# A change to a kernel

A Trainium2 kernel in raw Bass. Each change is traced through the code before it is run; then its result is given, and at the end why.

## The inputs

From the reference program:

~~~python
D_MODEL = 1024
BATCH = 1
SEQ = 512
DEPTH = 1
DEC_BATCH = 1
DEC_SEQ = 64
PAST_LEN = 128
CHUNK = 64
D_MIX = D_MODEL
D_A = D_MIX // 2
DK_A = 128
DV_A = 128
H_A = D_A // DV_A
A_CONV = 4
D_B = D_MIX // 4
B_BLOCKS = 4
B_BW = D_B // B_BLOCKS
B_CONV = 4
RG_C = 8.0
D_C = D_MIX - D_A - D_B
H_C = 4
DK_C = D_C // H_C
DV_C = D_C // H_C
N_MEM = 256
MEM_HEADS = 4
MEM_HEAD_DIM = D_MODEL // MEM_HEADS
D_FF = 2816
FFN_CONV = 3
RMS_EPS = 1e-6
IN_SIZES = (3 * D_A, D_A, H_A, H_A, D_B, D_B, H_C * DK_C, H_C * DK_C, D_C, D_C)
N_IN = sum(IN_SIZES)
kernel_name = "hybrid_gdn_rglru_hgrn2_stream_step"
~~~

The reference program's inputs, by name, type and shape:

~~~text
x_prompt: float32 [1, 512, 1024]
x_sample: float32 [1, 64, 1024]
cache_mem_k: float32 [1, 1, 256, 4, 256]
cache_mem_v: float32 [1, 1, 256, 4, 256]
state_a_conv: float32 [1, 1, 3, 1536]
state_a_S: float32 [1, 1, 4, 128, 128]
state_b_conv: float32 [1, 1, 3, 256]
state_b_h: float32 [1, 1, 256]
state_c_S: float32 [1, 1, 4, 64, 64]
state_ffn_conv: float32 [1, 1, 2, 5632]
mem_prompt: float32 [1, 256, 1024]
norm_mix: float32 [1, 1024]
w_in: float32 [1, 1024, 3592]
a_conv_w: float32 [1, 4, 1536]
a_A_log: float32 [1, 4]
a_dt_bias: float32 [1, 4]
a_norm: float32 [1, 128]
b_conv_w: float32 [1, 4, 256]
b_conv_b: float32 [1, 256]
b_w_r: float32 [1, 4, 64, 64]
b_b_r: float32 [1, 256]
b_w_i: float32 [1, 4, 64, 64]
b_b_i: float32 [1, 256]
b_lambda: float32 [1, 256]
c_lb_logits: float32 [1, 256]
c_norm: float32 [1, 64]
w_out: float32 [1, 1024, 1024]
norm_attn: float32 [1, 1024]
norm_mem: float32 [1, 1024]
w_q: float32 [1, 1024, 1024]
w_k: float32 [1, 1024, 1024]
w_v: float32 [1, 1024, 1024]
w_o: float32 [1, 1024, 1024]
norm_ffn: float32 [1, 1024]
w_up: float32 [1, 1024, 5632]
ffn_conv_w: float32 [1, 3, 5632]
ffn_conv_b: float32 [1, 5632]
w_down: float32 [1, 2816, 1024]
norm_final: float32 [1024]
~~~

## The kernel

This version passes the check below. Parts that the changes do not touch are left out, as marked.

~~~python
from contextlib import ExitStack
import concourse.bass as bass
from concourse import mybir
F32 = mybir.dt.float32
F32R = mybir.dt.float32r
U32 = mybir.dt.uint32
ALU = mybir.AluOpType
ACT = mybir.ActivationFunctionType
AX_X = mybir.AxisListType.X
P = 128
D = 1024
KC = D // P
# ... lines 13 to 25 left out
TILES = 5
LEVELS = 7
class Steps:
    def __init__(self, sem, rounds):
        self.sem, self.value, self.made = sem, {}, 0
        for r, names in rounds:
            for name in names:
                assert (r, name) not in self.value
                self.value[(r, name)] = len(self.value) + 1
    def at(self, r, name):
        return self.sem, self.value[(r, name)]
    def did(self, r, name):
        self.made += 1
        assert self.value[(r, name)] == self.made, (r, name)
        return self.sem, 1
# ... lines 41 to 53 left out
    for kind in ("b_x", "b_gate", "c_q", "c_f", "c_i"):
# ... lines 55 to 63 left out
OUTS = outputs_of_products()
G_OF = {o: g for g, o in enumerate(OUTS)}
# ... lines 66 to 77 left out
PAIR = {}
for _g, (_kind, _i) in enumerate(OUTS):
    PAIR[_g] = 0 if _kind in ("z", "c_g") else _g % 2 if _g < G_OF[("w_out", 0)] else (_g - G_OF[("w_out", 0)]) % 2
PREV = {g: max([x for x in range(g) if PAIR[x] == PAIR[g]], default=None) for g in PAIR}
# ... lines 82 to 86 left out
def hg_phases(c):
# ... lines 88 to 90 left out
    return out + ["kd", "kdt", "o", "ss", "on"]
def schedule():
# ... lines 93 to 97 left out
    def upto(kind, i):
        n = G_OF[(kind, i)] + 1
        part = [x for x in prod if x < n]
        del prod[:len(part)]
        return [y for g in part for y in parts(g) + [("post", g)]]
    def with_norm(s, kind):
        got = upto(kind, 0)
# ... lines 105 to 123 stand in the diff
    seq = [(c, ph) for c in range(TILES) for ph in gdn_phases(c)]
    hg = [(c, ph) for c in range(TILES) for ph in hg_phases(c)]
    lag = 1
    total, h, f = len(seq) + lag, 0, 0
    for i in range(total):
        for p, at in ((0, i), (2, 0), (1, i - lag)):
# ... lines 130 to 137 left out
            if 0 <= at < len(seq):
                c, ph = seq[at]
                if ph == "o" and c:
                    out.append(("gdn", c - 1, p, "oz"))
                out.append(("gdn", c, p, ph))
                if ph == f"T{levels_of(c) - 1}" and c < TILES - 1:
                    out.append(("gdn", c + 1, p, "diag"))
                if at == len(seq) - 1:
                    out += [("gdn", c, p, "oz")] + ([("mo", 0), ("mo", 1)] + wo[2:4] if p == 0 else [])
            if f < len(fill) and f * FILL_STEPS < (2 * i + p + 1) * len(fill):
                out.append(fill[f])
                f += 1
    out += [("hg", TILES - 1, "oz"), ("mo", 6), ("mo", 7)] + wo[4:6] + [("mo", 2), ("mo", 3)] + wo[6:8] + [("mix_out",)]
# ... lines 151 to 160 stand in the diff
            out += [("kt", i - 4)]
    out += [("norm", 1)]
    for i in range(8):
        got, h = upto("w_q", i), (i - 2) // 2
        if i == 1:
            got = [("kt", j) for j in range(4, 8)] + got
        if i >= 2:
            a, b = [[("s", "exp"), ("norm",)], [("pt",), ("pv",)]][i % 2]
            got = got[:2] + [("att", h, x) for x in a] + got[2:6] + [("att", h, x) for x in b] + got[6:]
# ... lines 170 to 176 stand in the diff
    out += [("split", 2, i) for i in range(8)] + with_norm(2, "up_gate")
    out += upto("up_val", NF - 1)
    for i in range(8):
        out += upto("down", i) + [("y", i - 1)] * (i > 0) + [("square", 3, i), ("y_weights", i)] + [("ends",)] * (i == 1)
# ... lines 181 to 186 left out
def build(nc, x_prompt, x_sample, cache_mem_k, cache_mem_v, state_a_conv, state_a_S, state_b_conv, state_b_h, state_c_S,
# ... lines 188 to 193 left out
    with ctx:
        def sb(name, shape, dt=F32, into=ctx):
            return into.enter_context(nc.sbuf_tensor("t_" + name, shape, dt))
        def sem(name):
            return ctx.enter_context(nc.semaphore(name))
# ... lines 199 to 240 left out
        hK = sb("hK", [P, 2, P], into=mix_ctx)
# ... lines 242 to 246 left out
        hQ, att = (xbT[:].rearrange("p a b -> p (a b)")[:, i * 512:(i + 1) * 512].rearrange("p (a b i) -> p a b i", a=2, b=2)
# ... lines 248 to 273 left out
        tail_f = sb("tail_f", [P, 2, 2, 44], into=ffn_ctx)
        ffn_ctx.close()
        pg = [ctx.enter_context(nc.psum_tensor(f"pg{i}", [P, 2, 512], F32)) for i in range(2)]
        pm = ctx.enter_context(nc.psum_tensor("pm", [P, 4, 512], F32))
        A, B, C, DD = (pm[:, i, :] for i in range(4))
# ... lines 279 to 284 stand in the diff
        def Tp(i, p):
            return heads(tmp[:, i, :])[:, 2 * p:2 * p + 2, :]
        def heads(ap):
            return ap.rearrange("p (h i) -> p h i", h=HEADS)
        def cols(v, n):
# ... lines 290 to 304 left out
        w_high = sem("w_high")
        w_low = sem("w_low")
        slot_done = sem("slot_done")
        SCHED = schedule()
        names = {
# ... lines 310 to 318 stand in the diff
        }
        order = {}
        for key, rounds in names.items():
            order[key] = Steps(sem(key), rounds)
        start_pe, start_dve, start_act, feed_act, feed_dve, norm_pe, norm_act = (order[k] for k in (
            "start_pe", "start_dve", "start_act", "feed_act", "feed_dve", "norm_pe", "norm_act"))
        def post_dve_names(kind, i):
            taps = [f"tap{j}" for j in range(CONV.get(kind, 0))]
            return ((["zero"] if (kind, i) == ("up_gate", 0) else []) + ["evac"] + (["state", "tail"] if kind in CONV else []) + taps + (["prod"] if kind == "up_val" else []))
        post_dve = Steps(sem("post_dve"), [(g, post_dve_names(*OUTS[g])) for g in range(len(OUTS))])
        post_act = Steps(sem("post_act"), [(g, {"qkv": ["silu"], "c_q": ["silu"], "b_gate": ["gelu"], "up_gate": ["silu"],
                                                "up_val": ["hi"], "z": ["silu"], "c_g": ["silu"], "c_f": ["sig"]}.get(OUTS[g][0], [])) for g in range(len(OUTS))])
        post_pool = Steps(sem("post_pool"), [(G_OF[("up_val", f)], ["lo"]) for f in range(NF)])
        gate_pe = Steps(sem("gate_pe"), [(0, ["turn", "gl"])])
        gate_dve = Steps(sem("gate_dve"), [(0, ["clear", "rows", "rows4", "arg", "pos", "neg", "g0", "g", "gc", "gl", "kd", "be"])])
        gate_act = Steps(sem("gate_act"), [(0, ["beta", "eA", "exp", "ln", "egc", "ekd"])])
# ... lines 335 to 337 left out
        rg_act = Steps(sem("rg_act"), [(0, ["exp", "ln"])] + [(1 + i, ["r", "i"]) for i in range(2)] + [
            (4 + i, ["a", "th"]) for i in range(2)] + [(6, ["mult"])])
        l2_pe = Steps(sem("l2_pe"), [(i, ["ss"]) for i in range(8)])
        l2_act = Steps(sem("l2_act"), [x for i in range(1, 12) for x in [(i - 3, ["ln"])] * (0 <= i - 3 < 8) + [(i - 1, ["sq"])] * (i - 1 < 8)] + [
# ... lines 342 to 351 left out
        gdn_act = [Steps(sem(f"gdn_act{p}"), [(c, ["gbe", "PT", "egb", "X0"] + per_level(c, "T", "T") + [
            "vn", "o", "osq", "ln", "exp"]) for c in range(TILES)]) for p in range(2)]
# ... lines 354 to 359 left out
        hg_dve = Steps(sem("hg_dve"), [(c, ["q0", "dk1", "dq1"] + [
            x for l in range(1, levels_of(c) + 1) for x in [f"qa{l}", f"qb{l}", f"att{l - 1}"] + (
                [f"dk{l + 1}", f"dq{l + 1}"] if l < levels_of(c) else [f"att{l}"])] + [
            "S00", "S10", "S01", "S11", "on"]) for c in range(TILES)])
        hg_act = Steps(sem("hg_act"), [(c, ["v0", "v1"] + [f"E{l}" for l in range(1, levels_of(c) + 1)] + [
            "ek0", "ek1", "eq", "eb", "kdt", "o", "osq", "ln", "exp"]) for c in range(TILES)])
        hg_pool = Steps(sem("hg_pool"), [(c, ["k0"] + [f"k{l}" for l in range(1, levels_of(c) + 1)] + ["kd", "qe"]) for c in range(TILES)])
        mo_pe = Steps(sem("mo_pe"), [(0, ["st"])])
# ... lines 368 to 374 stand in the diff
        at_pe = Steps(sem("at_pe"), [(h, ["s", "t", "pv"]) for h in range(HEADS)])
        at_dve = Steps(sem("at_dve"), [(0, ["clear"])] + [(h, ["max", "max4", "nmax", "rec", "norm", "norm4", "o0", "o1", "os"])
                                                         for h in range(HEADS)])
        at_act = Steps(sem("at_act"), [(h, [f"exp{c}" for c in range(TILES)] + ["pt0", "pt1", "pts"]) for h in range(HEADS)])
        ho_act = Steps(sem("ho_act"), [(j, ["hi"]) for j in range(8)])
        ho_dve = Steps(sem("ho_dve"), [(j, ["lo"]) for j in range(8)])
        y_dve = Steps(sem("y_dve"), [(k, ["w"]) for k in range(KC)] + [(KC, [f"y{c}" for c in (0, 2, 4)])])
        y_pe = Steps(sem("y_pe"), [(k, ["t"]) for k in range(KC)])
        y_act = Steps(sem("y_act"), [(k, ["y", "y4"]) for k in range(KC)] + [(KC, ["ln", "exp", "y1", "y3"])])
# ... lines 384 to 387 left out
        G_WOUT, G_WK, G_WQ, G_WO, G_UP, G_DOWN = (G_OF[(k, 0)] for k in ("w_out", "w_k", "w_q", "w_o", "up_gate", "down"))
        G_LAST_IN = G_WOUT - 1
# ... lines 390 to 408 left out
        def _(sp):
# ... lines 410 to 431 left out
            for n in range(len(SLOTS)):
# ... lines 433 to 445 left out
                if OUTS[g] == ("w_q", 0):
                    sp.wait_ge(*mem_pe.at(KC - 1, "t"))
                    sp.wait_ge(*mem_act.at(0, "sq1"))
# ... lines 449 to 456 left out
        def _(pe):
            def mm(out, lhsT, rhs, start=True, stop=True):
                return pe.matmul(out, lhsT, rhs, start=start, stop=stop)
            def part(g, n, k):
                kind, i = OUTS[g]
                ps = pg[PAIR[g]]
# ... lines 463 to 465 left out
                if begins:
                    if PREV[g] is None:
                        pe.wait_ge(*start_dve.at(0, "mix"))
                    else:
                        pe.wait_ge(*post_dve.at(PREV[g], "evac"))
                    if g == G_WK:
                        pe.wait_ge(*mem_dve.at(KC - 1, "lo"))
# ... lines 473 to 478 stand in the diff
                    pe.wait_ge(w_low, n + 1)
                if kind in ("w_k", "w_v"):
                    wh, wl = (w[:, n % HL, :].rearrange("p (k n) -> p k n", k=4) for w in (WH, WL))
                    for t in range(2):
                        o = ps[:, t, 0:N_MEM]
                        mh, ml = (m[:, 4 * j + k, t * P:(t + 1) * P] for m in (memH, memL))
                        mm(o, mh, wh[:, k, :], begins, False)
                        mm(o, mh, wl[:, k, :], False, False)
                        q = mm(o, ml, wh[:, k, :], False, ends)
                else:
                    wh, wl = (w[:, n % HL, :].rearrange("p (k n) -> p k n", k=KC) for w in (WH, WL))
                    xh, xl = (FH, FL) if kind == "down" else (XH, XL)
                    kk = OUT_ORDER[k] if g == G_WOUT else 8 * j + k
                    if g in (0, G_UP):
                        pe.wait_ge(*feed_dve.at(0 if g == 0 else 2, f"lo{k}"))
                    if g == G_WOUT:
                        pe.wait_ge(*mo_dve.at(kk, "lo"))
                    if g in (G_WO, G_WO + 1):
                        pe.wait_ge(*ho_dve.at(k, "lo"))
                    if g == G_DOWN:
                        pe.wait_ge(*post_pool.at(G_OF[("up_val", kk)], "lo"))
# ... lines 500 to 504 left out
            def norm(s):
                pe.wait_ge(*feed_dve.at(s, f"ns{KC - 1}"))
# ... lines 507 to 518 left out
            def start():
                pe.wait_ge(const_ready, EARLY_CONSTS)
                pe.wait_ge(mix_loaded, 16)
                pe.transpose(pg[1][:, 0, 0:KC], par_nat[0:KC, 0, :], ident[0:KC, 0:KC]).then_inc(*start_pe.did(0, "mix"))
# ... lines 523 to 533 left out
            def params():
# ... lines 535 to 541 left out
                mm(A[:, 0:8], ones[0:1, :], row8[0:1, :]).then_inc(*start_pe.did(0, "row8"))
            def gate_rows(part):
                if part == 0:
                    pe.wait_ge(*post_dve.at(0, "evac"))
# ... lines 546 to 550 left out
                if part == 2:
                    pe.wait_ge(*gate_dve.at(0, "g"))
                    mm(DD[:, 0:TILES * 4], upto_m[:], gv[:, 1, 0:TILES * 4])
                    mm(DD[:, 32:48], ones[:], gv[:, 1, 0:16])
                    mm(DD[:, 48:52], ones[0:SAMPLE, :], gv[0:SAMPLE, 1, 16:20]).then_inc(*gate_pe.did(0, "gl"))
            def l2(i):
                pe.wait_ge(*l2_act.at(i, "sq"))
                if i >= 2:
                    pe.wait_ge(*l2_act.at(i - 2, "ln"))
                else:
                    pe.wait_ge(*gate_dve.at(0, "gl"))
                for h in range(2):
                    q = mm(pm[:, 2 * (i % 2) + h, 0:HALF], ones[:], SQ[:, i % 2, h * HALF:(h + 1) * HALF])
                q.then_inc(*l2_pe.did(i, "ss"))
            def rg(i):
                if i > 1:
                    return
                pe.wait_ge(*post_dve.at(G_OF[("b_x", i)], "tap3"))
# ... lines 569 to 571 left out
                else:
                    pe.wait_ge(*l2_act.at(7, "ln"))
                for gate in range(2):
                    for h in range(2):
                        q = mm(pm[:, 2 * gate + h, 0:HALF], wr_bd[:, gate, i, :], xbT[:, i, h * HALF:(h + 1) * HALF])
                q.then_inc(*rg_pe.did(i, "gates"))
            def gdn(c, p, ph):
# ... lines 579 to 583 left out
                def each(out, lhs, rhs):
                    for h in range(2):
                        q = mm(out(h), lhs(h), rhs(h))
                    return q
                S = heads(Sa[:, 1 if c == TILES - 1 else 0, :])[:, 2 * p:2 * p + 2, :]
                qT_, kT_ = (qkvT[:, 4 * x + 2 * p:4 * x + 2 * p + 2, t0:t0 + n] for x in range(2))
                Pb, Qb = PAIR_BANKS[p]
                if ph == "rows":
                    if c == 0:
                        pe.wait_ge(*l2_dve.at(7, "n"))
# ... lines 594 to 600 stand in the diff
                    for x in range(2):
                        for h in range(2):
                            q = pe.transpose(half_of(Pb, x)[0:n, h, :], qkvT[:, 4 * (1 + x) + 2 * p + h, t0:t0 + n], ident[:])
                    q.then_inc(*did(c, "rows"))
                    pe.wait_ge(*pool_.at(c, "db"))
                    for x in range(2):
                        for h in range(2):
                            q = mm(half_of(Qb, x)[:, h, 0:n], ones[0:n, :], half_of(SQ[:, p, :], x)[0:n, h, 0:n])
# ... lines 609 to 653 left out
                elif ph == "ss":
                    pe.wait_ge(*act_.at(c, "osq"))
                    mm(half_of(level_banks(p, last)[0], 1)[:, :, 0:n], ones[:], T(0)[:, :, 0:n]).then_inc(*did(c, "ss"))
            def hg(c, ph):
                n, t0 = tile_len(c), tile_at(c)
                d4 = DD.rearrange("p (a b i) -> p a b i", a=2, b=2)
                d2 = DD[:, 0:256].rearrange("p (a i) -> p a i", a=2)
                if ph == "v":
                    pe.wait_ge(*post_dve.at(G_OF[("c_i", 1)], "evac"))
                    if c == 0:
                        pe.wait_ge(*rg_act.at(2, "i"))
                    else:
                        pe.wait_ge(*hg_act.at(c - 1, "ln"))
                    for i in range(2):
                        q = pe.transpose(d2[0:n, i, :], cvT[:, i, t0:t0 + n], ident[:])
                    q.then_inc(*hg_pe.did(c, "v"))
                elif ph[0] == "a":
# ... lines 671 to 682 stand in the diff
                    pe.wait_ge(*hg_dve.at(c, f"att{levels_of(c)}"))
                    for i in range(2):
                        q = pe.transpose(d2[0:n, i, :], hK[:, i, 0:n], ident[:])
                    q.then_inc(*hg_pe.did(c, "kd"))
                elif ph == "o":
# ... lines 688 to 692 left out
                    for i in range(2):
                        mm(d4[:, 0, i, 0:n], Sx[:, i, :], hE[:, i, 0:n], True, False)
                        mm(d4[:, 0, i, 0:n], vpad[0:n, i, 0, :], att[0:n, i, 0, 0:n], False, False)
                        q = mm(d4[:, 0, i, 0:n], vpad[0:n, i, 1, :], att[0:n, i, 1, 0:n], False, True)
# ... lines 697 to 701 left out
                elif ph == "ss":
                    pe.wait_ge(*hg_dve.at(c, "S11"))
                    pe.wait_ge(*hg_act.at(c, "osq"))
                    mm(d4[:, 0, :, 0:n], half_ones[:], hE[:, :, 0:n]).then_inc(*hg_pe.did(c, "ss"))
            def mix_out():
                pe.wait_ge(*gdn_dve[0].at(TILES - 1, "S"))
                pe.wait_ge(*gdn_act[0].at(TILES - 1, "ln"))
# ... lines 709 to 711 left out
            def mem(k):
                pe.wait_ge(mem_loaded, 16)
                if k >= 2:
                    pe.wait_ge(*mem_dve.at(k - 2, "lo"))
                else:
                    pe.wait_ge(*gdn_act[1].at(TILES - 1, "ln"))
                    pe.wait_ge(*gdn_dve[1].at(TILES - 1, "S"))
                    pe.wait_ge(*hg_act.at(TILES - 1, "ln"))
# ... lines 720 to 722 left out
            def kt(j):
                src = Kn if j < 4 else nat
                if j == 0:
                    pe.wait_ge(*post_dve.at(G_OF[("w_k", 3)], "evac"))
                    pe.wait_ge(*mem_dve.at(KC - 1, "lo"))
                    pe.wait_ge(*mo_act.at(8, "st"))
                if j == 4:
                    pe.wait_ge(cache_loaded, 16)
                    pe.wait_ge(*norm_act.at(1, "ln"))
# ... lines 732 to 738 left out
            def attention(h, ph):
                if ph == "s":
                    pe.wait_ge(*post_dve.at(G_OF[("w_q", 2 * h + 1)], "evac"))
# ... lines 742 to 780 left out
            def ends():
                pe.wait_ge(*norm_act.at(2, "ln"))
# ... lines 783 to 785 left out
            def finish():
                pe.wait_ge(*feed_dve.at(3, f"ns{KC - 1}"))
# ... lines 788 to 798 left out
        def _(v):
# ... lines 800 to 806 left out
            def start():
                v.wait_ge(*start_pe.at(0, "mix"))
                v.tensor_copy(par[:, 0:KC], pg[1][:, 0, 0:KC]).then_inc(*start_dve.did(0, "mix"))
# ... lines 810 to 812 left out
            def params():
# ... lines 814 to 821 left out
            def square(s, k):
                if k:
                    v.wait_ge(*feed_act.at(s, f"sq{k}"))
                    settle(feed_dve)
                    v.tensor_tensor(NS[:], NS[:], SQ[:, k % 2, :], ALU.add).then_inc(*feed_dve.did(s, f"ns{k}"))
            def split(s, k):
                name = ("mix", "attn", "ffn")[s]
                v.wait_ge(*feed_act.at(s, f"hi{k}"))
                v.scalar_tensor_tensor(XL[:, k, :], xT[:, k, :], col(name, k), XH[:, k, :].bitcast(F32), ALU.mult,
                                       ALU.subtract).then_inc(*feed_dve.did(s, f"lo{k}"))
# ... lines 832 to 839 left out
            def post(g):
# ... lines 841 to 843 left out
            def evacuate(g):
                kind, i = OUTS[g]
                ps = pg[PAIR[g]]
                if (kind, i) == ("up_gate", 0):
                    v.wait_ge(*at_pe.at(3, "pv"))
                    v.memset(pre_f[:, 0, 0:PRE], 0.0).then_inc(*post_dve.did(g, "zero"))
                v.wait_ge(slot_done, LAST_SLOT[g] + 1)
                if kind in ("w_out", "w_o", "down"):
                    if kind == "down":
                        pass
                    v.tensor_tensor(halves(xT[:, i, :]), ps[:, :, 0:HALF], halves(xT[:, i, :]), ALU.add)\
                        .then_inc(*post_dve.did(g, "evac"))
                    return
                if kind in ("w_k", "w_v"):
                    v.wait_ge(*mem_act.at(0, "exp"))
# ... lines 859 to 861 left out
                    q.then_inc(*post_dve.did(g, "evac"))
                    return
                v.wait_ge(*norm_act.at(0 if g < G_WOUT else 1 if kind == "w_q" else 2, "exp"))
                if kind == "gates":
                    v.tensor_tensor(halves(gT[:]), ps[0:8, :, 0:HALF], Rh[0:8], ALU.mult).then_inc(*post_dve.did(g, "evac"))
                    return
                if kind not in CONV:
                    to = {"z": zT, "b_gate": gateT, "c_q": cqT, "c_f": ckT, "c_i": cvT, "c_g": cgT, "w_q": qT}[kind]
                    v.tensor_tensor(halves(to[:, i, :]), ps[:, :, 0:HALF], Rh, ALU.mult).then_inc(*post_dve.did(g, "evac"))
# ... lines 871 to 875 left out
                v.tensor_tensor(halves(pre[:, PRE:PRE + TOK]), ps[:, :, 0:HALF], Rh, ALU.mult).then_inc(*post_dve.did(g, "evac"))
# ... lines 877 to 880 left out
                v.tensor_copy(pre[:, PRE + S0 - taps + 1:PRE + S0], past).then_inc(*post_dve.did(g, "state"))
# ... lines 882 to 889 left out
                q.then_inc(*post_dve.did(g, "tail"))
# ... lines 891 to 894 left out
                if kind == "up_val" and i:
                    v.wait_ge(*post_pool.at(g - 2, "lo"))
# ... lines 897 to 899 left out
                if bias is None:
                    v.tensor_scalar(acc, pre[:, off:off + TOK], w0, None, ALU.mult).then_inc(*post_dve.did(g, "tap0"))
                else:
                    v.tensor_scalar(acc, pre[:, off:off + TOK], w0, bias, ALU.mult, ALU.add).then_inc(*post_dve.did(g, "tap0"))
                for j in range(1, taps):
                    settle(post_dve)
                    v.scalar_tensor_tensor(acc, pre[:, off + j:off + j + TOK], par[:, wcol[j]:wcol[j] + 1], acc, ALU.mult,
                                           ALU.add).then_inc(*post_dve.did(g, f"tap{j}"))
                if kind == "up_val":
                    v.wait_ge(*post_act.at(g - 1, "silu"))
                    settle(post_dve)
                    v.tensor_tensor(fv[:], fg[:], fv[:], ALU.mult).then_inc(*post_dve.did(g, "prod"))
            def gv_(r):
                return gv[:, r, 0:TILES * HEADS]
            def gate_rows(part):
# ... lines 915 to 927 left out
                if part == 1:
                    v.wait_ge(*gate_act.at(0, "ln"))
# ... lines 930 to 934 left out
                if part == 2:
                    v.wait_ge(*gate_pe.at(0, "gl"))
                    v.tensor_copy(gv_(2), DD[:, 0:TILES * HEADS]).then_inc(*gate_dve.did(0, "gc"))
                    v.tensor_copy(gv_(5), DD[:, 32:32 + TILES * HEADS]).then_inc(*gate_dve.did(0, "gl"))
# ... lines 939 to 949 left out
            def rg(part):
                if part == 0:
# ... lines 952 to 954 left out
                    v.wait_ge(*rg_act.at(0, "ln"))
# ... lines 956 to 987 left out
            def hg_prep():
# ... lines 989 to 999 left out
                v.memset(hQ, 0.0).then_inc(*hgp_dve.did(0, "q"))
# ... lines 1001 to 1013 left out
            def gdn(c, p, ph):
# ... lines 1015 to 1066 left out
                elif ph == "o":
                    S = heads(Sa[:, 1 if c == TILES - 1 else 0, :])[:, 2 * p:2 * p + 2, :]
# ... lines 1069 to 1073 left out
                elif ph == "on":
                    o = qkvT[:, 2 * p:2 * p + 2, t0:t0 + n]
                    v.wait_ge(*act_.at(c, "exp"))
                    v.scalar_tensor_tensor(o, o, col("a_norm"), T(6)[:, :, 0:n], ALU.mult, ALU.mult).then_inc(*did("on"))
                elif ph == "oz":
                    o = qkvT[:, 2 * p:2 * p + 2, t0:t0 + n]
                    v.wait_ge(*gdn_dve[p].at(c, "on"))
                    v.wait_ge(*post_act.at(G_OF[("z", 2 * p + 1)], "silu"))
                    v.tensor_tensor(o, o, zT[:, 2 * p:2 * p + 2, t0:t0 + n], ALU.mult).then_inc(*gdn_oz[p].did(c, "oz"))
            def hg(c, ph):
# ... lines 1084 to 1090 stand in the diff
                def exponents(l):
                    s = 1 << (l - 1)
                    bb, E = parts(cbT[:, :, t0:t0 + n], s), parts(hE[:, :, 0:n], s)
                    ref = bb[:, :, :, 0, s - 1:s].to_broadcast([P, 2, n // (2 * s), s])
                    if l > 1:
                        v.wait_ge(*hg_pool.at(c, f"k{l - 1}"))
                    settle(hg_dve)
                    v.tensor_tensor(E[:, :, :, 0, :], ref, bb[:, :, :, 0, :], ALU.subtract).then_inc(*D_(f"dk{l}"))
                    v.tensor_tensor(E[:, :, :, 1, :], bb[:, :, :, 1, :], ref, ALU.subtract).then_inc(*D_(f"dq{l}"))
# ... lines 1100 to 1105 stand in the diff
                        v.tensor_tensor(aq, dq, over(ident[0:n, 0:n], HEADS), ALU.mult).then_inc(*D_("att0"))
                if ph == "v":
                    if c:
                        v.wait_ge(*hg_pe.at(c - 1, "S"))
# ... lines 1110 to 1113 left out
                    for par_ in range(2):
                        r = slice(64 * par_, 64 * par_ + 64)
                        q = v.tensor_copy(hQ[r, :, par_, 0:n], cqT[r, :, t0:t0 + n])
# ... lines 1117 to 1141 left out
                elif ph == "on":
                    o = cqT[:, :, t0:t0 + n]
                    v.wait_ge(*hg_act.at(c, "exp"))
                    v.scalar_tensor_tensor(o, o, col("c_norm"), hE[:, :, 0:n], ALU.mult, ALU.mult).then_inc(*D_("on"))
                elif ph == "oz":
                    o = cqT[:, :, t0:t0 + n]
                    v.wait_ge(*hg_dve.at(c, "on"))
# ... lines 1149 to 1152 left out
            def mo(j):
                v.wait_ge(*mo_act.at(j, "hi"))
                v.tensor_tensor(XL[:, j, :], mixed(j), XH[:, j, :].bitcast(F32), ALU.subtract).then_inc(*mo_dve.did(j, "lo"))
            def mem(k):
                v.wait_ge(*mem_act.at(1 + k, "hi"))
                v.scalar_tensor_tensor(memL[:, k, :], pm[:, 2 + k % 2, 0:N_MEM], col("mem", k), memH[:, k, :].bitcast(F32),
                                       ALU.mult, ALU.subtract).then_inc(*mem_dve.did(k, "lo"))
            def attention(h, ph):
# ... lines 1161 to 1170 left out
                elif ph == "norm":
                    v.wait_ge(*at_act.at(h, f"exp{TILES - 1}"))
                    v.reciprocal(rec, total).then_inc(*at_dve.did(h, "rec"))
                    settle(at_dve)
                    v.tensor_tensor(prob[:, 0:4, :], prob[:, 0:4, :], cols(rec[:, 0:4], N_MEM), ALU.mult).then_inc(*at_dve.did(h, "norm"))
                    v.tensor_scalar(prob[0:SAMPLE, 4, :], prob[0:SAMPLE, 4, :], rec[0:SAMPLE, 4:5], None, ALU.mult)\
                        .then_inc(*at_dve.did(h, "norm4"))
                elif ph == "pv":
                    v.wait_ge(*at_pe.at(h, "pv"))
                    for d in range(2):
                        v.tensor_copy(qT[:, 2 * h + d, 0:PROMPT], (B, DD)[d]).then_inc(*at_dve.did(h, f"o{d}"))
                    v.tensor_copy(qT[:, 2 * h:2 * h + 2, S0:TOK], C[:, 256:256 + 2 * SAMPLE].rearrange("p (d t) -> p d t", d=2))\
                        .then_inc(*at_dve.did(h, "os"))
            def heads_out(j):
                v.wait_ge(*ho_act.at(j, "hi"))
                v.tensor_tensor(XL[:, j, :], qT[:, j, :], XH[:, j, :].bitcast(F32), ALU.subtract).then_inc(*ho_dve.did(j, "lo"))
            def y_weights(k):
                v.wait_ge(*feed_act.at(3, f"sq{k}"))
# ... lines 1189 to 1193 left out
            def finish():
                v.wait_ge(*y_act.at(KC, "exp"))
# ... lines 1196 to 1205 left out
        def _(act):
# ... lines 1207 to 1228 left out
            def square(s, k):
                if s:
                    act.wait_ge(*post_dve.at((G_WOUT, G_WO, G_DOWN)[s - 1] + k, "evac"))
                if k == 0:
                    if s:
                        act.wait_ge(*norm_pe.at(s - 1, "ss"))
                    f(NS[:], xT[:, k, :], ACT.Square).then_inc(*feed_act.did(s, f"sq{k}"))
                else:
                    if k >= 2:
                        act.wait_ge(*feed_dve.at(s, f"ns{k - 1}" if k == 2 else f"ns{k - 2}"))
                    f(SQ[:, k % 2, :], xT[:, k, :], ACT.Square).then_inc(*feed_act.did(s, f"sq{k}"))
            def split(s, k):
# ... lines 1241 to 1250 left out
                f(XH[:, k, :], xT[:, k, :], ACT.Identity, scale=col(("mix", "attn", "ffn")[s], k)).then_inc(*feed_act.did(s, f"hi{k}"))
            def norm(s):
# ... lines 1253 to 1255 left out
                if s:
                    act.wait_ge(*post_dve.at((0, G_WOUT, G_WO)[s] - 1, "evac"))
                f(R[:].rearrange("p (h t) -> p h t", h=2), pm[:, 0:2, 0:HALF], ACT.Ln, bias=EPS, scale=1.0 / D).then_inc(*norm_act.did(s, "ln"))
                act.wait_ge(*norm_act.at(s, "ln"))
                f(R[:], R[:], ACT.Exp, scale=-0.5).then_inc(*norm_act.did(s, "exp"))
            def post(g):
                kind, i = OUTS[g]
                split_weights(LAST_SLOT[g] + HL)
                if kind == "qkv":
                    act.wait_ge(*post_dve.at(g, "tap3"))
                    f(qkvT[:, i, :], qkvT[:, i, :], ACT.Silu).then_inc(*post_act.did(g, "silu"))
                if kind == "c_q":
                    act.wait_ge(*post_dve.at(g, "evac"))
                    f(cqT[:, i, :], cqT[:, i, :], ACT.Silu).then_inc(*post_act.did(g, "silu"))
                if kind == "c_f":
                    act.wait_ge(*post_dve.at(g, "evac"))
                    f(ckT[:, i, :], ckT[:, i, :], ACT.Sigmoid).then_inc(*post_act.did(g, "sig"))
                if kind in ("z", "c_g"):
                    act.wait_ge(*post_dve.at(g, "evac"))
                    to = {"z": zT, "c_g": cgT}[kind][:, i, :]
                    f(to, to, ACT.Silu).then_inc(*post_act.did(g, "silu"))
                if kind == "b_gate":
                    act.wait_ge(*post_dve.at(g, "evac"))
                    f(gateT[:, i, :], gateT[:, i, :], ACT.Gelu_apprx_tanh).then_inc(*post_act.did(g, "gelu"))
                if kind == "up_gate":
                    act.wait_ge(*post_dve.at(g, "tap2"))
                    f(fg[:], fg[:], ACT.Silu).then_inc(*post_act.did(g, "silu"))
                if kind == "up_val":
                    act.wait_ge(*post_dve.at(g, "prod"))
                    f(FH[:, i, :], fv[:], ACT.Copy).then_inc(*post_act.did(g, "hi"))
            def gv_(r):
                return gv[:, r, 0:TILES * HEADS]
            def gate_rows(part):
                if part == 0:
# ... lines 1290 to 1295 left out
                    f(gv_(4), gv_(4), ACT.Exp, scale=-1.0).then_inc(*gate_act.did(0, "exp"))
                    act.wait_ge(*gate_act.at(0, "exp"))
                    f(gv_(4), gv_(4), ACT.Ln, bias=1.0).then_inc(*gate_act.did(0, "ln"))
# ... lines 1299 to 1305 left out
            def l2sq(i):
                if i >= 2:
                    act.wait_ge(*l2_pe.at(i - 2, "ss"))
                else:
                    act.wait_ge(*feed_dve.at(0, f"ns{KC - 1}"))
                act.wait_ge(*post_act.at(G_OF[("qkv", i)], "silu"))
                f(SQ[:, i % 2, :], qkvT[:, i, :], ACT.Square).then_inc(*l2_act.did(i, "sq"))
            def l2(i):
                act.wait_ge(*l2_pe.at(i, "ss"))
                f(rg_tmp(i).rearrange("p (h t) -> p h t", h=2), pm[:, 2 * (i % 2):2 * (i % 2) + 2, 0:HALF], ACT.Ln, bias=EPS)\
                    .then_inc(*l2_act.did(i, "ln"))
            def l2exp():
                act.wait_ge(*l2_act.at(7, "ln"))
                f(rg_tmp(0, 4), rg_tmp(0, 4), ACT.Exp, scale=-0.5, bias=LN_SCALE).then_inc(*l2_act.did(8, "exp0"))
                f(rg_tmp(4, 4), rg_tmp(4, 4), ACT.Exp, scale=-0.5).then_inc(*l2_act.did(8, "exp1"))
            def rg(part):
                if part == 0:
                    act.wait_ge(*rg_dve.at(0, "abs"))
                    f(small[:, 50:52], small[:, 50:52], ACT.Exp, scale=-1.0).then_inc(*rg_act.did(0, "exp"))
                    act.wait_ge(*rg_act.at(0, "exp"))
                    f(small[:, 50:52], small[:, 50:52], ACT.Ln, bias=1.0).then_inc(*rg_act.did(0, "ln"))
# ... lines 1327 to 1341 left out
            def hg_prep():
# ... lines 1343 to 1346 left out
            def gdn(c, p, ph):
# ... lines 1348 to 1352 left out
                if ph == "rows":
                    act.wait_ge(*pe_.at(c, "gb"))
                    if c:
                        act.wait_ge(*dve.at(c - 1, "on"))
# ... lines 1357 to 1397 left out
                elif ph == "ss":
                    act.wait_ge(*pe_.at(c, "ss"))
                    f(T(6)[:, :, 0:n], half_of(level_banks(p, last)[0], 1)[:, :, 0:n], ACT.Ln, bias=EPS, scale=1.0 / P).then_inc(*own.did(c, "ln"))
                    act.wait_ge(*own.at(c, "ln"))
                    f(T(6)[:, :, 0:n], T(6)[:, :, 0:n], ACT.Exp, scale=-0.5).then_inc(*own.did(c, "exp"))
            def hg(c, ph):
                n, t0 = tile_len(c), tile_at(c)
                D_ = lambda name: hg_act.did(c, name)
                d4 = DD.rearrange("p (a b i) -> p a b i", a=2, b=2)
                d2 = DD[:, 0:256].rearrange("p (a i) -> p a i", a=2)
                def E(l):
                    act.wait_ge(*hg_dve.at(c, f"dq{l}"))
# ... lines 1410 to 1418 left out
                elif ph == f"a{levels_of(c)}":
                    act.wait_ge(*hg_pool.at(c, f"k{levels_of(c)}"))
                    act.wait_ge(*hg_dve.at(c, f"qb{levels_of(c)}"))
# ... lines 1422 to 1429 left out
                elif ph == "o":
                    act.wait_ge(*hg_pe.at(c, "o"))
                    act.wait_ge(*hg_pe.at(c, "S"))
                    f(cqT[:, :, t0:t0 + n], d4[:, 0, :, 0:n], ACT.Copy).then_inc(*D_("o"))
                    f(hE[:, :, 0:n], d4[:, 0, :, 0:n], ACT.Square).then_inc(*D_("osq"))
                    if c >= TILES - 2:
                        r, to = (0, pc_S) if c == TILES - 2 else (1, sc_S)
                        act.wait_ge(*hg_dve.at(c, "S11"))
# ... lines 1438 to 1440 left out
                elif ph == "ss":
                    act.wait_ge(*hg_pe.at(c, "ss"))
                    f(hE[:, :, 0:n], d4[:, 0, :, 0:n], ACT.Ln, bias=EPS, scale=1.0 / 64).then_inc(*D_("ln"))
                    act.wait_ge(*hg_act.at(c, "ln"))
                    f(hE[:, :, 0:n], hE[:, :, 0:n], ACT.Exp, scale=-0.5).then_inc(*D_("exp"))
            def mixed(j):
                return qkvT[:, j, :] if j < 4 else gateT[:, j - 4, :] if j < 6 else cqT[:, j - 6, :]
            def mo(j):
# ... lines 1449 to 1455 left out
                f(XH[:, j, :], mixed(j), ACT.Copy).then_inc(*mo_act.did(j, "hi"))
# ... lines 1457 to 1465 left out
            def memsq():
                act.wait_ge(mem_loaded, 16)
                act.wait_ge(stored, 16 * MIX_STORES)
                for t in range(2):
                    f(Kn[:, t, :], nat[:, t, :], ACT.Square, accum_out=mstat[:, t:t + 1]).then_inc(*mem_act.did(0, f"sq{t}"))
                act.wait_ge(*mem_act.at(0, "sq1"))
                f(mstat[:, 2:4], mstat[:, 0:2], ACT.Ln, bias=EPS, scale=1.0 / D).then_inc(*mem_act.did(0, "ln"))
                act.wait_ge(*mem_act.at(0, "ln"))
                f(mstat[:, 4:6], mstat[:, 2:4], ACT.Exp, scale=-0.5).then_inc(*mem_act.did(0, "exp"))
            def mem(k):
                act.wait_ge(*mem_pe.at(k, "t"))
                f(memH[:, k, :], pm[:, 2 + k % 2, 0:N_MEM], ACT.Identity, scale=col("mem", k)).then_inc(*mem_act.did(1 + k, "hi"))
            def kt(j):
                if j == 0:
                    act.wait_ge(*post_dve.at(G_OF[("w_k", 3)], "evac"))
                    act.dma_start(mem_k_out[0, 0].rearrange("(c p) h d -> p c (h d)", p=P), Kn[:]).then_inc(stored, 16)
                if j == 4:
                    act.wait_ge(*post_dve.at(G_OF[("w_v", 3)], "evac"))
# ... lines 1484 to 1487 left out
            def attention(h, ph):
                if ph == "exp":
                    act.wait_ge(*at_dve.at(h, "nmax"))
                    for c in range(TILES):
                        n = tile_len(c)
                        f(prob[0:n, c, :], pm[0:n, c // 2, (c % 2) * 256:(c % 2 + 1) * 256], ACT.Exp, scale=1.0 / 16,
                          bias=astat[0:n, 1, c:c + 1], accum_out=astat[0:n, 2, c:c + 1]).then_inc(*at_act.did(h, f"exp{c}"))
                elif ph == "pt":
                    act.wait_ge(*at_pe.at(h, "t"))
                    for t in range(2):
                        f(PT[:, t, 0:PROMPT], (DD, A)[t], ACT.Copy).then_inc(*at_act.did(h, f"pt{t}"))
# ... lines 1499 to 1539 left out
        def _(pool):
# ... lines 1541 to 1598 left out
            def post(g):
# ... lines 1600 to 1605 left out
                    pool.tensor_tensor(FL[:, i, :], fv[:], FH[:, i, :].bitcast(F32), ALU.subtract).then_inc(*post_pool.did(g, "lo"))
            def gdn(c, p, ph):
# ... lines 1608 to 1639 left out
            def hg(c, ph):
# ... lines 1641 to 1648 left out
                elif ph[0] == "b":
                    l = int(ph[1:])
                    s = 1 << (l - 1)
                    def first(ap):
# ... lines 1653 to 1697 left out
~~~

## The check

Each version is built for the chip and then run in the instruction-level simulator with its race detector on. The run must end, and the outputs must be finite and agree with the reference within bounds. A version can fail by a data race, a semaphore race, a deadlock, NaN or inf, wrong values, a read of memory that it has not written, or a refusal by the build. The simulator fills memory that was never written with NaN and refuses most reads of bytes that still belong to an earlier tile. The race detector takes semaphore waits and drains, with what follows from them, as order. Queue order serves between TensorE's matmuls and transposes, except in the row-tile case below; on another engine it does not order a compute instruction's write after an earlier compute instruction's read, whatever the distance. It also counts as data races, when nothing orders them, two engines on one PSUM bank and 32-partition quadrant, reads included; two matmuls from different row tiles of one tiling mode into one bank and quadrant; and two Pool instructions in which different Q7 cores both read or both write the same 16 partitions, the cores being counted from each operand's start partition. A wait on an engine's compute instruction covers its earlier compute instructions. Most reads of SBUF or PSUM bytes last written under another tensor's name are refused, padding included.

## Change 1, to the kernel above

~~~diff
--- before.py
+++ after.py
@@ -105,19 +105,19 @@
         return got[:-1] + [("norm", s), got[-1]]
     first = upto("gates", 0)
     for k in range(KC):
-        out += [("x", k), ("split", 0, k)]
+        out += [("x", k), ("split", 0, k), ("square", 0, k)]
         if k >= 3:
             out += first[k - 3:k - 2]
-    out += first[KC - 3:-1] + [("params",)] + [("square", 0, k) for k in range(KC)] + upto("qkv", 0)[:-1]
-    out += [("norm", 0), first[-1], ("post", 1), ("gate_rows", 0)]
+    out += first[KC - 3:-1] + [("params",)] + upto("qkv", 0)[:-1]
+    out += [("norm", 0), first[-1], ("post", 1)]
     for i in range(1, 12):
         got = upto("qkv", i)
         out += got[:-1] + [("l2", i - 3)] * (0 <= i - 3 < 8) + got[-1:] + [("l2sq", i - 1)] * (i - 1 < 8)
-        out += [("gate_rows", i)] * (i < 4)
+        out += [("gate_rows", i - 1)] * (i < 5)
     out += upto("b_x", 0) + [("l2exp",)] + upto("b_x", 1) + upto("b_gate", 1)
     for i, (kind, j) in enumerate([("c_q", 0), ("c_q", 1), ("c_f", 0), ("c_f", 1), ("c_i", 0)]):
-        out += [("rg", i)] + upto(kind, j)
-    out += [("hg_prep",)] + [("gdn", 0, p, "diag") for p in range(2)] + upto("c_i", 1)
+        out += [("rg", i)] + [("gdn", 0, p, "diag") for p in range(2) if p == i] + upto(kind, j)
+    out += [("hg_prep",)] + upto("c_i", 1)
     fill = upto("c_g", 1)
     wo = upto("w_out", 0)
     fill += [("mo", 4), ("mo", 5)] + wo[:2]
@@ -151,10 +151,10 @@
     out += wo[8:] + [("square", 1, 0)]
     for i in range(1, 8):
         out += upto("w_out", i) + [("square", 1, i)]
-        if i == 4:
+        if i >= 4:
+            out += [("mem", k) for k in range(3 * (i - 4), min(KC, 3 * (i - 3)))]
+        if i == 6:
             out += [("memsq",)]
-        if i >= 4:
-            out += [("mem", 2 * (i - 4)), ("mem", 2 * (i - 4) + 1)]
     for i in range(8):
         out += upto(("w_k", "w_v")[i // 4], i % 4) + [("split", 1, i)]
         if i >= 4:
@@ -170,7 +170,7 @@
         out += got
     p0, p1 = upto("w_o", 0), upto("w_o", 1)
     ho = [("heads_out", j) for j in range(8)]
-    out += ho[:3] + p0[:1] + [("att", 3, "s"), ("att", 3, "exp")] + ho[3:6] + p0[1:5] + [("att", 3, "norm")] + p0[5:6] + p1[:1]
+    out += ho[:3] + [("att", 3, "s"), ("att", 3, "exp")] + p0[:1] + ho[3:6] + p0[1:5] + [("att", 3, "norm")] + p0[5:6] + p1[:1]
     out += [("att", 3, "pt")] + p1[1:4] + [("att", 3, "pv")] + ho[6:] + p1[4:6] + p0[6:] + [("square", 2, 0)] + p1[6:] + [("square", 2, 1)]
     for i in range(2, 8):
         out += upto("w_o", i) + [("square", 2, i)]
@@ -279,6 +279,8 @@
         PAIR_BANKS = ((pm[:, 0, :], pm[:, 1, :]), (pm[:, 2, :], pg[1][:, 1, :]))
         def half_of(bank, i):
             return bank[:, 256 * i:256 * i + 256].rearrange("p (h i) -> p h i", h=2)
+        def hg_bank(l):
+            return pg[1][:, 0, :] if l % 2 else DD
         def level_banks(p, l):
             b = PAIR_BANKS[p]
             return (b[1], b[0]) if l % 2 else (b[0], b[1])
@@ -310,9 +312,9 @@
             "start_pe": [(0, ["mix"] + [f"x{k}" for k in range(KC)] + ["par", "row8"])],
             "start_dve": [(0, ["mix"] + [f"x{k}" for k in range(KC)] + ["par", "pad"])],
             "start_act": [(0, [f"x{k}" for k in range(KC)])],
-            "feed_act": [(0, [f"hi{k}" for k in range(KC)] + [f"sq{k}" for k in range(KC)])] + [
+            "feed_act": [(0, [x + str(k) for k in range(KC) for x in ("hi", "sq")])] + [
                 (s, [f"sq{k}" for k in range(KC)] + [f"hi{k}" for k in range(KC) if s < 3]) for s in range(1, 4)],
-            "feed_dve": [(0, [f"lo{k}" for k in range(KC)] + [f"ns{k}" for k in range(1, KC)])] + [
+            "feed_dve": [(0, ["lo0"] + [x + str(k) for k in range(1, KC) for x in ("lo", "ns")])] + [
                 (s, [f"ns{k}" for k in range(1, KC)] + [f"lo{k}" for k in range(KC) if s < 3]) for s in range(1, 4)],
             "norm_pe": [(s, ["ss"]) for s in range(4)],
             "norm_act": [(s, ["ln", "exp"]) for s in range(3)],
@@ -368,7 +370,7 @@
         mo_act = Steps(sem("mo_act"), [(j, ["hi"]) for j in OUT_ORDER] + [(8, ["st"])])
         mo_dve = Steps(sem("mo_dve"), [(j, ["lo"]) for j in OUT_ORDER])
         mem_pe = Steps(sem("mem_pe"), [(k, ["t"]) for k in range(KC)])
-        mem_act = Steps(sem("mem_act"), [(0, ["sq0", "sq1", "ln", "exp"])] + [(1 + k, ["hi"]) for k in range(KC)])
+        mem_act = Steps(sem("mem_act"), [(1 + k, ["hi"]) for k in range(KC)] + [(0, ["sq0", "sq1", "ln", "exp"])])
         mem_dve = Steps(sem("mem_dve"), [(k, ["lo"]) for k in range(KC)])
         kt_pe = Steps(sem("kt_pe"), [(j, ["t"]) for j in range(8)])
         kt_act = Steps(sem("kt_act"), [(j, ["t"]) for j in range(8)])
@@ -473,6 +475,7 @@
                     if g == G_WQ:
                         pe.wait_ge(*feed_dve.at(1, f"lo{KC - 1}"))
                     if g == G_WOUT + 1:
+                        pe.wait_ge(*hg_dve.at(TILES - 1, "on"))
                         pe.wait_ge(*gdn_act[1].at(TILES - 1, "ln"))
                         pe.wait_ge(*gdn_dve[1].at(TILES - 1, "S"))
                 if k == 0:
@@ -594,7 +597,7 @@
                         pe.wait_ge(*post_act.at(G_OF[("qkv", 11)], "silu"))
                         pe.wait_ge(*rg_act.at(2, "i"))
                         if p:
-                            pe.wait_ge(*post_dve.at(PREV[G_WOUT + 1] if PAIR[G_WOUT + 1] else PREV[G_WOUT], "evac"))
+                            pe.wait_ge(*post_dve.at(PREV[G_WOUT + 1], "evac"))
                     else:
                         pe.wait_ge(*dve.at(c - 1, "S"))
                         pe.wait_ge(*act_.at(c - 1, "ln"))
@@ -671,12 +674,14 @@
                     l = int(ph[1:])
                     pe.wait_ge(*hg_pool.at(c, f"k{l}"))
                     pe.wait_ge(*hg_dve.at(c, f"qb{l}" if l else "q0"))
-                    if l:
-                        pe.wait_ge(*hg_dve.at(c, f"att{l - 1}"))
-                    else:
+                    if l > 1:
+                        pe.wait_ge(*hg_dve.at(c, f"att{l - 2}"))
+                    elif l and c == 0:
+                        pe.wait_ge(*post_dve.at(PREV[G_WOUT + 1], "evac"))
+                    elif l == 0:
                         pe.wait_ge(*hg_act.at(c, "v1"))
                     for i in range(2):
-                        q = mm(d4[0:n, i, :, 0:n], hK[:, i, 0:n], hQ[:, i, :, 0:n])
+                        q = mm(hg_bank(l).rearrange("p (a b i) -> p a b i", a=2, b=2)[0:n, i, :, 0:n], hK[:, i, 0:n], hQ[:, i, :, 0:n])
                     q.then_inc(*hg_pe.did(c, f"A{l}"))
                 elif ph == "kdt":
                     pe.wait_ge(*hg_pool.at(c, "kd"))
@@ -1084,7 +1089,6 @@
                 n, t0 = tile_len(c), tile_at(c)
                 d4 = DD.rearrange("p (a b i) -> p a b i", a=2, b=2)
                 aq = att.rearrange("p a b i -> p (a b) i")[0:n, :, 0:n]
-                dq = heads(DD)[0:n, :, 0:n]
                 D_ = lambda name: hg_dve.did(c, name)
                 def parts(ap, s):
                     return ap.rearrange("p i (b h r) -> p i b h r", h=2, r=s)
@@ -1100,6 +1104,7 @@
                 def keep(l):
                     v.wait_ge(*hg_pe.at(c, f"A{l}"))
                     settle(hg_dve)
+                    dq = heads(hg_bank(l))[0:n, :, 0:n]
                     if l:
                         v.copy_predicated(aq, over(lev[0:n, l - 1, 0:n].bitcast(U32), HEADS), dq).then_inc(*D_(f"att{l}"))
                     else:
~~~

### Trace

1. The hunks, in order.
- Schedule, start: `("square", 0, k)` moves in beside `("split", 0, k)`. `("gate_rows", 0)` leaves its place after `("post", 1)`, and the loop now emits `("gate_rows", i - 1)` for i = 1..4. `gdn(0, p, "diag")` moves to before `c_q` 0 (p = 0) and `c_q` 1 (p = 1).
- Schedule, memory: `mem` runs three per trip from i = 4, and `memsq` comes after them at i = 6.
- Schedule, attention: head 3's "s" and "exp" come before `p0[:1]`.
- `hg_bank(l)`: odd levels use `pg[1][:, 0, :]`, even levels DD.
- Steps tables: `feed_act` and `feed_dve` round 0 interleaved; `mem_act` puts the "hi" rounds first.
- PE: `G_WOUT + 1` gains a wait on `hg_dve` "on"; the gdn p = 1 wait is simplified; the A{l} waits change and their output goes to `hg_bank(l)`.
- DVE: `dq` is formed in `keep(l)` from `hg_bank(l)`.

2. Does the new round-0 order agree with the counters? ACT now makes hi0, sq0, hi1, sq1, ..., hi7, sq7. The table `x + str(k) for k ... for x in ("hi", "sq")` gives the same. DVE makes lo0; `square(0, 0)` does nothing under `if k:`; then lo1, ns1, ..., lo7, ns7. The table is `["lo0"]` and then lo, ns from 1, so `did` asserts nothing.

3. SQ slots in the squares. k = 2 writes SQ[0] and k = 3 writes SQ[1]; both wait for `ns1`. k = 7 writes SQ[1] after `ns5`, which was its previous reader. The wait names are looked up in the new table, so the values follow. DVE waits for `sq{k}` before each add, and NS is written by sq0, which precedes sq1 on the semaphore. `settle(feed_dve)` stands before each add. The reuse is covered.

4. `gate_rows` against `l2`, trip by trip. The loop emits `got[:-1] + [("l2", i - 3)] ... + got[-1:] + [("l2sq", i - 1)]` and only then `gate_rows`.
- Before: part 0 ahead of the loop, part 1 at i = 1, part 2 at i = 2, `l2(0)` at i = 3.
- After: i = 1 gives `l2sq(0)`, part 0. i = 2 gives `l2sq(1)`, part 1. i = 3 gives `l2(0)`, the post of qkv 3, `l2sq(2)`, part 2. i = 4 gives `l2(1)` and later part 3.
So `l2(0)` now stands ahead of `gate_rows(2)`. Does anything in `l2(0)` need part 2?

5. PE's `l2(0)` first passes `pe.wait_ge(*l2_act.at(0, "sq"))`, which ACT can satisfy. With i = 0 below 2 it then takes the else branch: `pe.wait_ge(*gate_dve.at(0, "gl"))`. In `gate_dve` the names are clear, rows, rows4, arg, pos, neg, g0, g, gc, gl, so the value waited for is 10.

6. Who makes the tenth increment? DVE, in `gate_rows(part)` under `if part == 2:`, where `v.wait_ge(*gate_pe.at(0, "gl"))` comes first, followed by the `gc` and `gl` copies out of DD. `gate_pe` is ["turn", "gl"], so that wait is for 2. The second increment of `gate_pe` sits on the last matmul into `DD[:, 48:52]`, in PE's own `gate_rows` under `if part == 2:`. In the new list PE reaches it after `l2(0)`.

7. Could PE get to it anyway? A wait stands in PE's instruction stream and holds what follows it. TensorE's pull-ahead, in the Trainium skill's page on TensorE, concerns LDWEIGHTS only; matmuls stay in program order, and here the later matmuls sit behind a wait. Could another place fill the counter? `Steps.did` asserts each name once and in order, so value 10 is reached only by "gl". The diff leaves PE's `l2` and both `gate_rows` functions unchanged. The dispatcher that walks `SCHED` is left out, but every `did` table relies on each engine following this list order. The cycle is: PE `l2(0)` → DVE `gl` → PE `gate_pe` "gl" → behind PE `l2(0)`. It depends on no timing.

8. Does something else fail before that point? Up to i = 3 the altered work is the squares (steps 2 and 3) and the later parts 0 and 1. PE's part 0 waits for `post_dve.at(0, "evac")`, whose post comes in `first[-1]` before the loop. Delaying these parts removes no printed wait. The rest of part 0 and part 1 is left out in places and is not guessed at.

9. The memory hunk: i = 4 gives mem 0, 1, 2; i = 5 gives 3, 4, 5; i = 6 gives 6, 7 and then `memsq`; i = 7 has `range(9, 8)`, which is empty. `mem_act` is thus made as hi for rounds 1..8, then sq0, sq1, ln, exp, as in the new table. The `w_k` evacuation still waits for "exp", and `w_k` comes after. Each `mem(k)` with k ≥ 2 waits for `lo` of k - 2, the last user of its bank.

10. `hg_bank`: A{l} for l ≥ 2 waits for `att{l-2}`, the previous reader of the same bank. A1 at c = 0 waits for the evacuation of `PREV[G_WOUT + 1]`, the last pair-1 product. A1 at c > 0 has no explicit bank wait, but `hg_dve.at(c, "qb1")` comes after tile c - 1's "on" in the counter, so the old reads are covered. `kd` waits for the last `att`, and `G_WOUT + 1` waits for the last "on". Both operands remain legal PSUM: matmul output, and one PSUM tensor input for VectorE.

11. The early `diag` work depends partly on left-out lines of `gdn`. In the attention hunk, "s" and "exp" stay in their order relative to each other and to "norm".

12. Weighing: the steps table would let the kernel be generated, because per-semaphore production order is intact. The one certain fault is the PE cycle at trip i = 3: a TensorE wait for `gate_dve` 10, whose production needs a later TensorE matmul. No printed line breaks it, and it is met before the changed hgrn, memory and attention parts. The forecast is that the run stops with engines waiting on each other.

Verdict before the run: it deadlocks (chance of passing: 3 in 100).

### Result

The version deadlocked.

~~~text
DeadlockException: Deadlock detected!
simulate(): machine quiescent with 30 timeline(s) still parked — deadlock:
  Core 0: PE waits for DVE, DVE waits for PE.
  Core 0: PE is stuck at I-708 (Matmult, kernel.py:461): gate_dve (Sem128) is 8 and must be >= 10. DVE I-8490 (TensorCopy, 
~~~

## Trying a fix

Steps 4 to 7 found this: PE is the waiting side, at the `l2(0)` matmul made through `mm`. `gate_dve` at 8 is "g"; the missing 10 is "gl", from DVE's part 2, which waits for the PE matmuls listed behind `l2(0)`. The cut message ends before DVE's values.

~~~diff
--- before.py
+++ after.py
@@ -113,6 +113,6 @@
     for i in range(1, 12):
         got = upto("qkv", i)
-        out += got[:-1] + [("l2", i - 3)] * (0 <= i - 3 < 8) + got[-1:] + [("l2sq", i - 1)] * (i - 1 < 8)
-        out += [("gate_rows", i - 1)] * (i < 5)
+        out += got[:-1] + [("gate_rows", i - 1)] * (i < 5) + [("l2", i - 3)] * (0 <= i - 3 < 8) + got[-1:]
+        out += [("l2sq", i - 1)] * (i - 1 < 8)
     out += upto("b_x", 0) + [("l2exp",)] + upto("b_x", 1) + upto("b_gate", 1)
     for i, (kind, j) in enumerate([("c_q", 0), ("c_q", 1), ("c_f", 0), ("c_f", 1), ("c_i", 0)]):
~~~

At i = 3 PE now issues part 2 before `l2(0)`, so value 10 can arrive, while every gate part still follows its trip's product matmuls. DVE and ACT keep the order of the passing kernel for posts, gates and `l2sq`. Each product's weights are likely split already, as `l2` in that same place needs. The hidden risk is the early `diag` work and the `mem` steps ahead of `memsq`, whose buffer sharing rests on left-out lines. Chance of passing: 77 in 100.

The patched version passed the check.

The pass confirms that part 2 now precedes `l2(0)` on PE, and the fault is cured with the wait kept (the patched version was not run on a chip). Part of the delay is given up: on DVE and ACT the gate parts stand again where they did before the change, and only PE takes each behind its trip's product matmuls. The forecast's remarks on weight splitting and buffer sharing rested on left-out lines, and no hunk was tested alone.

## Why change 1 failed

A wait holds all later work of its engine, so what it waits for may not depend on that work. The rule comes from the code's in-order streams, and the Trainium skill's page on debugging hangs names unsatisfiable semaphore waits as a cause. A chip would hang too (not run). Before the change part 2 stood at the end of trip i = 2, ahead of `l2(0)`, and that place protected the wait.

The trace in hindsight. The verdict was right, by the real cause. Steps 4 to 7 decided it and hold: the trip order, the value waited for, its maker on DVE and the PE matmul behind `l2(0)`. Step 7 inferred from the `did` tables that each engine follows the list, because the dispatcher is left out; the message agrees. The pass of the patched version bears out, for the simulator, the squares of steps 2 and 3, the memory order of step 9 and the `hg_bank` waits of step 10, all of which the patch left as they were. Step 11 left the early `diag` work open, since it rested on left-out `gdn` lines; that pass covers it as well.

To carry over. When a schedule moves a producing phase later, list each wait whose counter it feeds and check that no engine meets that wait before work of its own on which the awaited increment depends, directly or through another engine. Within one trip of a loop, the place of the phase in the list decides this as much as the trip number does.
